# A change to a kernel

A Trainium2 kernel in Tile for eight cores. Each change is traced through the code before it is run; then its result is given, and at the end why.

## The inputs

From the reference program:

~~~python
D_MODEL = 1024
BATCH = 1
SEQ = 1024
DEPTH = 1
CHUNK = 64
Q_BLOCK = 128
HEAD_DIM = 64
FOX_HEADS = 8
SB_HEADS = 8
FOX_WIDTH = FOX_HEADS * HEAD_DIM
SB_WIDTH = SB_HEADS * HEAD_DIM
MIX_WIDTH = FOX_WIDTH + SB_WIDTH
IN_SPLITS = (FOX_WIDTH, FOX_WIDTH, FOX_WIDTH, FOX_WIDTH, FOX_HEADS,
             SB_WIDTH, SB_WIDTH, SB_WIDTH, SB_WIDTH)
IN_WIDTH = 4 * FOX_WIDTH + FOX_HEADS + 4 * SB_WIDTH
DEEPNORM_ALPHA = (2.0 * DEPTH) ** 0.25
DEEPNORM_BETA = (8.0 * DEPTH) ** -0.25
LN_EPS = 1e-5
kernel_name = "hybrid_fox_stickbreaking_deepnorm_adaln"
_drawn_inputs = setup_float32
def setup_float32(seed: int = 0) -> dict:
    key = jax.random.key(0)
    ks = jax.random.split(key, 16)
    x = jax.random.normal(ks[0], (BATCH, SEQ, D_MODEL), jnp.float32)
    c = jax.random.normal(ks[1], (BATCH, D_MODEL), jnp.float32)
    w_ada = jax.random.normal(ks[2], (DEPTH, D_MODEL, 3 * D_MODEL), jnp.float32) * (0.5 * D_MODEL ** -0.5)
    b_ada = 0.02 * jax.random.normal(ks[3], (DEPTH, 3 * D_MODEL), jnp.float32)
    col_scale = []
    for idx, w in enumerate(IN_SPLITS):
        is_value = idx in (2, 6)
        col_scale.append(jnp.full((w,), DEEPNORM_BETA if is_value else 1.0, jnp.float32))
    col_scale = jnp.concatenate(col_scale)
    w_in = jax.random.normal(ks[4], (DEPTH, D_MODEL, IN_WIDTH), jnp.float32) * (D_MODEL ** -0.5) * col_scale
    b_f = 2.0 + 0.5 * jax.random.normal(ks[5], (DEPTH, FOX_HEADS), jnp.float32)
    w_out = jax.random.normal(ks[6], (DEPTH, MIX_WIDTH, D_MODEL), jnp.float32) * (MIX_WIDTH ** -0.5) * DEEPNORM_BETA
    ln_g = 1.0 + 0.02 * jax.random.normal(ks[7], (DEPTH, D_MODEL), jnp.float32)
    ln_b = 0.02 * jax.random.normal(ks[8], (DEPTH, D_MODEL), jnp.float32)
    return {"x": x, "c": c, "w_ada": w_ada, "b_ada": b_ada, "w_in": w_in, "b_f": b_f,
            "w_out": w_out, "ln_g": ln_g, "ln_b": ln_b}
def setup_float32(seed=0):
    import zlib
    import numpy as np
    out = dict(_drawn_inputs(seed))
    spreads = {}
    factors = {'b_ada': 8.0, 'b_f': 64.0, 'ln_g': 8.19, 'ln_b': 8.56}
    for name, (base, spread) in spreads.items():
        noise = np.random.default_rng([zlib.crc32(name.encode()), seed]).standard_normal(out[name].shape)
        drawn = base * np.exp(spread * noise) if base else spread * noise
        out[name] = __import__('jax').numpy.asarray(drawn.astype(out[name].dtype))
    for name, factor in factors.items():
        out[name] = (out[name] * factor).astype(out[name].dtype)
    return out
def setup_inputs():
    return {k: jnp.asarray(v).astype(jnp.bfloat16) for k, v in setup_float32(0).items()}
~~~

## The kernel

This version passes the check below.

~~~python
import contextlib
from concourse import mybir
import concourse.bass as bass
from concourse import dve_ops
from concourse.libnrt import PhysicalAddress, get_dma_mask_from_physical, logical_to_physical_core_id
F32 = mybir.dt.float32
BF = mybir.dt.bfloat16
AF = mybir.ActivationFunctionType
ALU = mybir.AluOpType
ALPHA = 2.0 ** 0.25
EPS = 1e-5
NEG = -1e30
GROUPS = [list(range(8))]
PIECES = [(0, 512), (512, 768), (768, 1024)]
def input_shard_spec():
    cores = ("core_a", "core_b", "hbm")
    return {"c": (None, cores), "w_ada": (None, cores, None), "x": (None, cores, None)}
def kernel(tc, ins, outs):
    nc = tc.nc
    ET = mybir.EngineType
    with contextlib.ExitStack() as es:
        sb = es.enter_context(tc.sbuf_pool(name="sb", bufs=1))
        pa = es.enter_context(tc.psum_pool(name="pa", bufs=2))
        pb = es.enter_context(tc.psum_pool(name="pb", bufs=3))
        pc = es.enter_context(tc.psum_pool(name="pc", bufs=1))
        es.enter_context(tc.manual_schedule(engines={ET.PE, ET.Activation, ET.DVE, ET.SP, ET.Pool}))
        _body(tc, nc, ins, outs[0], sb, pa, pb, pc, es)
def _body(tc, nc, ins, out, sb, pa, pb, pc, es):
    x, c, w_ada, b_ada = ins["x"], ins["c"], ins["w_ada"], ins["b_ada"]
    w_in, b_f, w_out = ins["w_in"], ins["b_f"], ins["w_out"]
    ln_g, ln_b = ins["ln_g"], ins["ln_b"]
    V, A, G, PE, SP = nc.vector, nc.scalar, nc.gpsimd, nc.tensor, nc.sync
    def T(shape, dt, name):
        return sb.tile(shape, dt, name=name)
    def PA(name, dt=F32):
        return pa.tile([128, 2, 512], dt, name=name, tag="A")
    def PB(name, dt=F32):
        return pb.tile([128, 512], dt, name=name, tag="B")
    def PC(name, dt=F32):
        return pc.tile([128, 512], dt, name=name, tag="C")
    def after(ins_, on):
        tc.add_manual_dep(ins_.ins, on.ins.name,
                          mybir.DependencyInfo(mybir.DependencyClass.Sync, mybir.DependencyReason.DATA), reason="queue order")
    def mm(out_, lhsT, rhs, start, stop=True, skip=False, **kw):
        return PE.matmul(out_, lhsT=lhsT, rhs=rhs, start=start, stop=stop, skip_group_check=skip, **kw)
    ccol = T([128, 1], BF, "ccol")
    A.dma_start(out=ccol[:], in_=c[0:1, :].rearrange("o p -> p o"))
    xm = T([128, 1024], BF, "xm")
    for i in range(2):
        SP.dma_start(out=xm[:, i * 512:(i + 1) * 512], in_=x[0, :, i * 512:(i + 1) * 512])
    wa = T([128, 3072], BF, "wa")
    A.dma_start(out=wa[:, 1024:2048], in_=w_ada[0, :, 1024:2048])
    bada = T([24, 128], BF, "bada")
    A.dma_start(out=bada[:], in_=b_ada[0].rearrange("(t p) -> t p", p=128))
    W = T([128, 8, 513], BF, "W")
    goff = {0: (0, 2056), 1: (512, 2568), 2: (1536, 3592), 3: (1024, 3080)}
    def loadw(g, eng, id_):
        return [eng.dma_start(
            out=W[:, :, g * 128 + s * 64: g * 128 + (s + 1) * 64],
            in_=w_in[0, :, bass.ds(id_ * 64 + goff[g][s], 64)].rearrange("(t p) c -> p t c", p=128)) for s in range(2)]
    pid = SP.partition_id()
    loadw(3, SP, pid)
    SP.dma_start(out=W[:, :, 512:513], in_=w_in[0, :, bass.ds(pid + 2048, 1)].rearrange("(t p) c -> p t c", p=128))
    loadw(0, SP, pid)
    pieces = []
    for i, (a0, a1) in enumerate(PIECES):
        R = (a1 - a0) // 8
        nt = 128 // R
        pieces.append(dict(i=i, a0=a0, a1=a1, w=a1 - a0, h=a0 // 512, nj=a1 // 128, R=R, nt=nt, cw=1024 // nt,
                           Y=T([128, a1 - a0], BF, f"Y{i}"), ya=T([128, 8, R], BF, f"ya{i}"),
                           gat=T([128, 8, 1024 // nt], BF, f"gat{i}")))
    allcol = T([128, 8, 8], F32, "allcol")
    allsh = T([128, 8, 8], F32, "allsh")
    xd = nc.dram_tensor("xd", [8, 128, 1024], BF)
    allgate = T([128, 8, 8], F32, "allgate")
    uT = [T([128, 8, 2, 128], BF, f"uT{h}") for h in range(4)]
    bufs = [allcol, allgate] + uT + [p["ya"] for p in pieces] + [p["gat"] for p in pieces] + [allsh, xd]
    SH, XD = len(bufs) - 2, len(bufs) - 1
    idb = T([128, 128], BF, "idb")
    G.memset(idb[:], 0.0)
    G.affine_select(idb[:], idb[:], pattern=[[-1, 128]], compare_op=ALU.not_equal, fill=1.0, base=0, channel_multiplier=1)
    mh = T([128, 1], F32, "mh")
    G.memset(mh[:], -0.5)
    cx = es.enter_context(tc.collective(replica_groups=GROUPS, shared_outs=[b_[:] for b_ in bufs], sems=len(bufs)))
    def exchange(k, src, **pat):
        n_ = cx.remote_dma_broadcast_einops(bufs[k][:] if not 2 <= k < 6 else bufs[k][:].rearrange("p r t s -> p r (t s)"),
                                            src, remote_sem=cx.sems[k], **pat)
        return lambda: cx.wait_inc(cx.sems[k], n_, acquire=[bufs[k][:]])
    wrm = T([128, 512], BF, "wrm")
    V.memset(wrm[:], 0.0)
    qa = T([128, 1024], BF, "qa")
    ka = T([128, 1024], BF, "ka")
    qf = T([128, 1024], BF, "qf")
    kf = T([128, 1024], BF, "kf")
    qs = T([128, 1024], BF, "qs")
    ks = T([128, 1024], BF, "ks")
    VV = T([128, 8, 128], BF, "VV")
    for t_ in (ks[0:64, :], qf[64:128, :], kf[64:128, :]):
        V.memset(t_, 0.0)
    def warm(n, name):
        d_ = PA(name)[:, 0, :]
        for _ in range(n):
            mm(d_, wrm[:, 0:128], wrm[:], True)
    th = T([128, 1], F32, "th")
    cs = T([128, 1], BF, "cs")
    A.activation(th[:], ccol[:], AF.Tanh, scale=0.5)
    ones64 = T([128, 64], BF, "ones64")
    G.memset(ones64[:], 1.0)
    selS = T([128, 8, 32], BF, "selS")
    G.memset(selS[:], 1.0)
    G.affine_select(selS[:], selS[:], pattern=[[1, 8], [-1, 32]], compare_op=ALU.is_gt, fill=0.0, base=0, channel_multiplier=0)
    ML = T([128, 8, 128], BF, "ML")
    NL = T([128, 8, 128], BF, "NL")
    ctri = T([128, 128], F32, "ctri")
    onesf = T([128, 128], F32, "onesf")
    idf = T([128, 128], F32, "idf")
    selN = T([128, 128], BF, "selN")
    for t_, v_ in ((ML, 0.0), (NL, 0.0)):
        G.memset(t_[:].rearrange("p a b -> p (a b)").bitcast(F32), v_)
    for t_, v_ in ((ctri, 1.0), (onesf, 1.0), (idf, 0.0)):
        G.memset(t_[:], v_)
    G.memset(selN[64:96, :], 0.0)
    G.memset(selN[96:128, :], 1.0)
    st = T([128, 2, 6], F32, "st")
    mv = T([128, 2], F32, "mv")
    for i in range(2):
        V.bn_stats(st[:, i, :], xm[:, i * 512:(i + 1) * 512])
    V.scalar_tensor_tensor(cs[:], th[:], 1.0, ccol[:], op0=ALU.add, op1=ALU.mult)
    V.bn_aggr(mv[:], st[:].rearrange("p a b -> p (a b)"))
    ve1 = T([128, 1], F32, "ve1")
    rs1 = T([128, 1], F32, "rs1")
    V.tensor_scalar(ve1[:], mv[:, 1:2], EPS, None, op0=ALU.add)
    G.tensor_tensor(rs1[:], ve1[:], mh[:], op=ALU.pow)
    pm = PC("pm")
    for j in range(8, 16):
        mm(pm[:, j:j + 1], wa[:, j * 128:(j + 1) * 128], cs[:], j == 8, skip=True)
    warm(2, "warmt")
    nmr = T([128, 1], F32, "nmr")
    xn = T([128, 1024], BF, "xn")
    xnT = [T([128, 256], BF, f"xnT{h}") for h in range(4)]
    V.scalar_tensor_tensor(nmr[:], mv[:, 0:1], -1.0, rs1[:], op0=ALU.mult, op1=ALU.mult)
    A.activation(xn[:, 512:1024], xm[:, 512:1024], AF.Identity, bias=nmr[:, 0:1], scale=rs1[:, 0:1])
    V.tensor_scalar(xn[:, 0:256], xm[:, 0:256], mv[:, 0:1], rs1[:, 0:1], op0=ALU.subtract, op1=ALU.mult)
    colS, colH, colG = (T([128, 8], F32, f"col{k}") for k in range(3))
    colop = V.tensor_scalar(colS[:], pm[:, 8:16], 0.5, None, op0=ALU.mult)
    V.tensor_scalar(xn[:, 256:512], xm[:, 256:512], mv[:, 0:1], rs1[:, 0:1], op0=ALU.subtract, op1=ALU.mult)
    rcv_col = exchange(0, colS[:], repeat="R p f -> S p R f")
    rcv_u = []
    for h in range(4):
        tp = PB(f"tp{h}", BF)
        for t in range(2):
            PE.transpose(tp[:, t * 128:(t + 1) * 128], xn[:, (h * 2 + t) * 128:(h * 2 + t + 1) * 128], idb[:])
        ev = V.tensor_copy(xnT[h][:], tp[:, 0:256])
        rcv_u.append(exchange(2 + h, xnT[h][:], repeat="R p f -> S p R f"))
        if h == 0:
            after(SP.dma_start(out=wa[:, 0:1024], in_=w_ada[0, :, 0:1024]), ev)
    tpc = PC("tpc", BF)
    PE.transpose(tpc[:, 0:24], bada[:], idb[0:24, 0:24])
    bT = T([128, 24], F32, "bT")
    V.tensor_copy(bT[:], tpc[:, 0:24])
    def xrows():
        xf = xd.rearrange("r p c -> (r p) c")
        for p in pieces:
            R, cw = p["R"], p["cw"]
            for e in range(p["nt"]):
                SP.dma_start(out=p["xr"][e * R:(e + 1) * R, :], in_=xf[bass.ds(pid * R + p["a0"], R), e * cw:(e + 1) * cw])
    rcv_col()
    for r_ in rcv_u:
        r_()
    msum = T([128, 16], F32, "msum")
    V.tensor_reduce(msum[:, 8:16], allcol[:].rearrange("p r j -> p j r"), axis=mybir.AxisListType.X, op=ALU.add)
    sc1 = T([128, 8], F32, "sc1")
    V.scalar_tensor_tensor(sc1[:], msum[:, 8:16], 1.0, bT[:, 8:16], op0=ALU.add, op1=ALU.add)
    shT = T([128, 8], BF, "shT")
    Wm = T([128, 8, 513], BF, "Wm")
    def scalew(lo, hi, ts=range(8)):
        return [V.tensor_scalar(Wm[:, t, lo:hi], W[:, t, lo:hi], sc1[:, t:t + 1], None, op0=ALU.mult) for t in ts]
    bias = T([128, 3], F32, "bias")
    def biasof(gk):
        bp = PC(f"bp{gk}")
        for t in range(8):
            mm(bp[:, 0:1], W[:, t, gk * 128:(gk + 1) * 128], shT[:, t:t + 1], t == 0, t == 7)
        V.tensor_copy(bias[:, gk:gk + 1], bp[:, 0:1])
    warm(5, "warm1")
    scalew(384, 513)
    scq = scalew(0, 128)
    for ins_ in loadw(1, SP, pid):
        after(ins_, scq[4])
    bfc = T([128, 1], BF, "bfc")
    SP.dma_start(out=bfc[:], in_=b_f[0:1, bass.ds(pid, 1)].to_broadcast([128, 1]))
    marks = {}
    wo = T([128, 8, 1024], BF, "wo")
    lng, lnb = {}, {}
    for p in pieces:
        i, R, nt, cw = p["i"], p["R"], p["nt"], p["cw"]
        p["xr"] = T([128, cw], BF, f"xr{i}")
        if R not in lng:
            lng[R] = T([128, cw], BF, f"lng{R}")
            lnb[R] = T([128, cw], BF, f"lnb{R}")
    wv = w_out[0].rearrange("(s r d) c -> s d r c", s=2, d=64)
    def late():
        after(SP.dma_start(out=wa[:, 2048:3072], in_=w_ada[0, :, 2048:3072]), marks["colH"])
        loadw(2, SP, pid)
        SP.dma_start(out=wo[0:64, :, :], in_=wv[0])
    def later():
        after(SP.dma_start(out=wo[64:128, :, :], in_=wv[1]), marks["colG"])
        for R in lng:
            nt, cw = 128 // R, 1024 * R // 128
            for e in range(nt):
                SP.dma_start(out=lng[R][e * R:(e + 1) * R, :], in_=ln_g[0:1, e * cw:(e + 1) * cw].to_broadcast([R, cw]))
                SP.dma_start(out=lnb[R][e * R:(e + 1) * R, :], in_=ln_b[0:1, e * cw:(e + 1) * cw].to_broadcast([R, cw]))
    def shift():
        V.tensor_reduce(msum[:, 0:8], allsh[:].rearrange("p r j -> p j r"), axis=mybir.AxisListType.X, op=ALU.add)
        V.tensor_tensor(shT[:], msum[:, 0:8], bT[:, 0:8], op=ALU.add)
    vb = T([128, 129], F32, "vb")
    qs8 = T([128, 1], F32, "qs8")
    def biases():
        bp = PC("bp")
        for t in range(8):
            mm(bp[:, 0:129], shT[:, t:t + 1].to_broadcast([128, 128]), W[:, t, 384:513], t == 0, skip=True)
        for t in range(8):
            mm(bp[:, 132:133], W[:, t, 0:128], shT[:, t:t + 1], False, skip=True)
        V.tensor_copy(vb[:], bp[:, 0:129])
        V.tensor_copy(bias[:, 0:1], bp[:, 132:133])
        V.tensor_scalar(qs8[:], bias[:, 0:1], 0.125, None, op0=ALU.mult)
    mF = T([128, 128], BF, "mF")
    mS = T([128, 128], BF, "mS")
    idn = T([128, 128], BF, "idn")
    hA = T([128, 128], BF, "hA")
    hB = T([128, 128], BF, "hB")
    ntri = T([128, 128], BF, "ntri")
    pairM = {R: T([128, 128], F32, f"pairM{R}") for R in lng}
    pairN = {R: T([128, 128], F32, f"pairN{R}") for R in lng}
    epc = {R: T([128, 1], F32, f"epc{R}") for R in lng}
    V.memset(qs[0:64, :], 0.0)
    for R, m_ in epc.items():
        V.memset(m_[:], EPS / (ALPHA * ALPHA) * 1024 * R / 128)
    zer = T([128, 8], F32, "zer")
    V.memset(zer[:], 0.0)
    nlx = T([128, 8], F32, "nlx")
    V.memset(nlx[:, 0:1], 0.0)
    V.memset(ML[:, :, 98:101], -1.0)
    V.memset(NL[:, :, 96:98], 1.0)
    for t_, v_ in [(idn, 0.0), (hA, 0.0), (hB, 0.0), (mF, 0.0), (mS, 0.0), (ntri, -1.0)] + [(m_, 0.0) for m_ in pairM.values()]:
        V.memset(t_[:], v_)
    ks8 = ks[0:32, :].rearrange("p (b k) -> p b k", b=8)
    G.affine_select(ks8, ks8, pattern=[[-1, 8], [0, 128]], compare_op=ALU.not_equal, fill=-1.0, base=0, channel_multiplier=1)
    G.affine_select(ctri[:], ctri[:], pattern=[[1, 128]], compare_op=ALU.is_ge, fill=0.0, base=0, channel_multiplier=-1)
    G.affine_select(idn[:], idn[:], pattern=[[-1, 128]], compare_op=ALU.not_equal, fill=-1.0, base=0, channel_multiplier=1)
    G.affine_select(selN[96:128, :], selN[96:128, :], pattern=[[0, 128]], compare_op=ALU.is_ge, fill=0.0, base=-2, channel_multiplier=1)
    G.affine_select(selN[96:128, :], selN[96:128, :], pattern=[[0, 128]], compare_op=ALU.is_ge, fill=0.0, base=4, channel_multiplier=-1)
    tpre = T([128, 1], F32, "tpre")
    A.activation(tpre[:], mh[:], AF.Softplus)
    BIG, SM, HU = 1e25, 1e-10, 1e12
    pm2 = PC("pm2")
    def shiftcol():
        for j in range(8):
            mm(pm2[:, j:j + 1], wa[:, j * 128:(j + 1) * 128], cs[:], j == 0, skip=True)
        marks["colH"] = V.tensor_scalar(colH[:], pm2[:, 0:8], 0.5, None, op0=ALU.mult)
        return exchange(SH, colH[:], repeat="R p f -> S p R f")
    def put(t_, base, cm, fill, op=ALU.not_equal, step=1):
        G.affine_select(t_, t_, pattern=[[step, 128]], compare_op=op, fill=fill, base=base, channel_multiplier=cm)
    put(hA[0:64, :], 0, -2, BIG)
    put(hA[0:64, :], -1, -2, 1.0)
    put(hB[0:64, :], 1, 2, -HU, ALU.is_ge, -1)
    put(hB[0:64, :], -1, -2, -SM)
    put(hA[64:128, :], 0, -2, 1.0)
    put(hA[64:128, :], -1, -2, BIG)
    put(hB[64:128, :], -1, -2, -HU, ALU.is_ge, 1)
    put(hB[64:128, :], -1, -2, -SM)
    vp = [PB(f"vp{b}") for b in range(3)]
    def vmm(ts):
        for sti in range(8):
            b, i = divmod(sti, 3)
            for t in ts:
                mm(vp[b][:, i * 129:(i + 1) * 129], uT[t // 2][:, sti, t % 2, :], Wm[:, t, 384:513], t == 0 and i == 0, skip=True)
    QK0 = PA("qk0")
    def qk0(ts):
        for t in ts:
            for h in range(2):
                mm(QK0[:, h, :], Wm[:, t, 0:128], uT[t // 2][:, 4 * h:4 * h + 4, t % 2, :], t == 0, t == 7)
    def scaleact(lo, hi, ts):
        for t in ts:
            A.activation(Wm[:, t, lo:hi], W[:, t, lo:hi], AF.Identity, scale=sc1[:, t:t + 1])
    negb = T([128, 1], F32, "negb")
    for tq in range(4):
        vmm(range(2 * tq, 2 * tq + 2))
        if tq == 2:
            shiftcol()()
            late()
        qk0(range(2 * tq, 2 * tq + 2))
    scalew(128, 256, range(4))
    scaleact(128, 256, range(4, 8))
    shift()
    biases()
    V.scalar_tensor_tensor(negb[:], bfc[:], -1.0, vb[:, 128:129], op0=ALU.mult, op1=ALU.subtract)
    nlf = T([128, 8], F32, "nlf")
    for b in range(3):
        n = 3 if b < 2 else 2
        v3 = vp[b][:, 0:n * 129].rearrange("p (a b) -> p a b", b=129)
        A.activation(nlf[:, b * 3:b * 3 + n], v3[:, :, 128], AF.Softplus, bias=negb[:], scale=-1.0)
    def vadd(b):
        n = 3 if b < 2 else 2
        v3 = vp[b][:, 0:n * 129].rearrange("p (a b) -> p a b", b=129)
        V.tensor_tensor(VV[:, b * 3:b * 3 + n, :], v3[:, :, 0:128],
                        vb[:, 0:128].rearrange("p (o c) -> p o c", o=1).to_broadcast([128, n, 128]), op=ALU.add)
    V.tensor_tensor_scan(nlx[:, 1:8], nlf[:, 0:7], zer[:, 0:7], 0.0, op0=ALU.add, op1=ALU.add)
    nfp = PC("nfp")[:, 0:8]
    r1 = T([128, 8], F32, "nr1")
    r2 = T([128, 8], F32, "nr2")
    vadd(0)
    vadd(1)
    vadd(2)
    k0 = PA("k0")
    kt = {0: k0[:, 0, :]}
    def kmm(h, ts):
        if h not in kt:
            kt[h] = PC("k1")[:]
        for t in ts:
            mm(kt[h], Wm[:, t, 128:256], uT[t // 2][:, 4 * h:4 * h + 4, t % 2, :], t == 0, t == 7)
    kmm(0, range(0, 4))
    mm(nfp, ctri[:], nlf[:], True, False)
    mm(nfp, onesf[:], nlx[:], False, True)
    kmm(0, range(4, 8))
    V.tensor_copy(NL[:, :, 98], nfp)
    V.tensor_tensor(r1[:], nfp, NL[:, :, 98], op=ALU.subtract)
    V.tensor_copy(NL[:, :, 99], r1[:])
    V.tensor_tensor(r2[:], r1[:], NL[:, :, 99], op=ALU.subtract)
    V.tensor_copy(NL[:, :, 100], r2[:])
    A.activation(qa[:, 512:1024], QK0[:, 1, :], AF.Identity, bias=qs8[:, 0:1], scale=0.125)
    V.tensor_scalar(qa[:, 0:512], QK0[:, 0, :], bias[:, 0:1], 0.125, op0=ALU.add, op1=ALU.mult)
    G.affine_select(mF[:], mF[:], pattern=[[1, 128]], compare_op=ALU.is_ge, fill=NEG, base=0, channel_multiplier=-1)
    G.affine_select(mS[:], mS[:], pattern=[[1, 128]], compare_op=ALU.is_gt, fill=NEG, base=0, channel_multiplier=-1)
    G.affine_select(ntri[:], ntri[:], pattern=[[-1, 128]], compare_op=ALU.is_ge, fill=0.0, base=0, channel_multiplier=1)
    G.affine_select(idf[:], idf[:], pattern=[[-1, 128]], compare_op=ALU.not_equal, fill=1.0, base=0, channel_multiplier=1)
    def nfrow(h):
        np_ = PB(f"nr{h}")
        for b in range(4):
            mm(np_[:, b * 128:(b + 1) * 128], NL[:, 4 * h + b, :], idb[:], True)
        A.copy(kf[96:101, h * 512:(h + 1) * 512], np_[96:101, :])
    nfb = T([128, 1024], F32, "nfb")
    def nfbc(h):
        nbp = PB(f"nbp{h}")
        mm(nbp[:], selN[64:128, :], kf[64:128, h * 512:(h + 1) * 512], True)
        A.copy(nfb[:, h * 512:(h + 1) * 512], nbp[:])
    ms = k0[:, 1, :]
    for gk in (1, 2):
        for t in range(8):
            mm(ms[:, gk - 1:gk], W[:, t, gk * 128:(gk + 1) * 128], shT[:, t:t + 1], gk == 1 and t == 0, skip=True)
    for j in range(8):
        mm(ms[:, 2 + j:3 + j], wa[:, (16 + j) * 128:(17 + j) * 128], cs[:], False, skip=True)
    marks["colG"] = V.tensor_scalar(colG[:], ms[:, 2:10], 0.5, None, op0=ALU.mult)
    V.tensor_copy(bias[:, 1:3], ms[:, 0:2])
    V.tensor_scalar(ka[:, 0:512], kt[0], bias[:, 1:2], None, op0=ALU.add)
    rcv_gate = exchange(1, colG[:], repeat="R p f -> S p R f")
    later()
    G.tensor_copy(qf[0:64, :], qa[0:64, :])
    G.tensor_copy(qs[64:128, :], qa[64:128, :])
    nfrow(0)
    nfrow(1)
    kmm(1, range(0, 4))
    nfbc(0)
    gsum = T([128, 8], F32, "gsum")
    gT = T([128, 8], BF, "gT")
    gall = T([128, 1024], BF, "gall")
    wg = T([128, 8, 4, 258], BF, "wg")
    wsum = T([128, 8], F32, "wsum")
    wmean = T([128, 8], F32, "wmean")
    wm2 = T([128, 2, 8], BF, "wm2")
    def gatev():
        rcv_gate()
        V.tensor_reduce(gsum[:], allgate[:].rearrange("p r j -> p j r"), axis=mybir.AxisListType.X, op=ALU.add)
        V.tensor_tensor(gsum[:], gsum[:], bT[:, 16:24], op=ALU.add)
        V.tensor_scalar(gT[:], gsum[:], 0.5 / ALPHA, None, op0=ALU.mult)
    def gateall():
        gtp = PA("gtp")
        for r in range(8):
            mm(gtp[:, r // 4, (r % 4) * 128:(r % 4 + 1) * 128], gT[:, r:r + 1].to_broadcast([128, 128]), idb[:], True)
        A.copy(gall[:], gtp[:].rearrange("p a b -> p (a b)"))
        for p in pieces:
            G.memset(p["gat"][:].rearrange("p r c -> p (r c)").bitcast(F32), 0.0)
        for R, m_ in pairM.items():
            nt = 128 // R
            for k in range(-(nt - 1), nt):
                G.affine_select(m_[:], m_[:], pattern=[[-1, 128]], compare_op=ALU.not_equal, fill=1.0 / 1024, base=k * R, channel_multiplier=1)
            G.tensor_scalar(pairN[R][:], m_[:], -1.0, None, op0=ALU.mult)
    def wgv(rs_):
        for r in rs_:
            V.custom_op(dve_ops.TENSOR_TENSOR_REDUCE, out=wg[:, r, :, 0:256], in0=wo[:, r, :].rearrange("p (e c) -> p e c", e=4),
                        in1=gall[:].rearrange("p (e c) -> p e c", e=4), s0=0.0, s1=1.0, accum_out=wsum[:, r:r + 1])
    def wgm():
        V.tensor_scalar(wmean[:], wsum[:], -1.0 / 1024, None, op0=ALU.mult)
        V.tensor_copy(wm2[:, 0, :], wmean[:])
        V.tensor_tensor(wm2[:, 1, :], wmean[:], wm2[:, 0, :], op=ALU.subtract)
        for z in range(2):
            V.tensor_copy(wg[:, :, :, 256 + z], wm2[:, z, :].rearrange("p (r o) -> p r o", o=1).to_broadcast([128, 8, 4]))
    def xsums():
        for p in pieces:
            p["xs"] = T([128, 1], F32, f"xs{p['i']}")
            xj = T([128, p["cw"]], BF, f"xj{p['i']}")
            A.activation(xj[:], p["xr"][:], AF.Identity, accum_out=p["xs"][:])
    gb = [T([128, 512], F32, f"gb{h}") for h in range(2)]
    gs = [T([128, 512], F32, f"gs{h}") for h in range(2)]
    gp = {}
    def gmm(h, ts):
        if ts[0] == 0:
            gp[h] = PC(f"gp{h}")
        for t in ts:
            mm(gp[h][:], Wm[:, t, 256:384], uT[t // 2][:, 4 * h:4 * h + 4, t % 2, :], t == 0, t == 7)
        if ts[-1] == 7:
            if h == 0:
                A.activation(gb[h][:], gp[h][:], AF.Identity, bias=bias[:, 2:3])
            else:
                V.tensor_scalar(gb[h][:], gp[h][:], bias[:, 2:3], None, op0=ALU.add)
    L = {}
    mcol = T([128, 8, 2], F32, "mcol")
    junk = [T([128, 512], BF, f"junk{i}") for i in range(2)]
    def first(*two):
        zt = PA(f"z1_{two[0][2]}_{two[0][3]}")
        act = []
        for n_, (i, kc, h, j) in enumerate(two):
            n1 = min(512, (i + 1) * 128 - kc * 512)
            q0, q1 = max(j * 128, h * 512), (h + 1) * 512
            n2 = q1 - q0
            sp = PB(f"s1_{i}_{kc}")
            zp = zt[:, n_, :]
            mm(sp[:, 0:n1], qa[0:64, i * 128:(i + 1) * 128], ka[0:64, kc * 512:kc * 512 + n1], True)
            mm(zp[:, 0:n2], ka[64:128, j * 128:(j + 1) * 128], qa[64:128, q0:q1], True)
            if kc * 512 + n1 == (i + 1) * 128:
                mm(sp[:, n1 - 128:n1], hA[0:64, :], hB[0:64, :], False, skip=True)
            if q0 == j * 128:
                mm(zp[:, 0:128], hA[64:128, :], hB[64:128, :], False, skip=True)
            s0 = -3.0e38 if kc == 0 else mcol[:, i, 0:1]
            V.custom_op(dve_ops.TENSOR_TENSOR_REDUCE_ADD_MAX, out=junk[kc][:, 0:n1], in0=sp[:, 0:n1], in1=nfb[:, kc * 512:kc * 512 + n1],
                        s0=s0, s1=1.0, accum_out=mcol[:, i, kc:kc + 1])
            act.append((h, j, n2, zp))
        for h, j, n2, zp in act:
            L[(h, j)] = T([128, n2], BF, f"L_{h}_{j}")
            A.activation(L[(h, j)][:], zp[:, 0:n2], AF.Softplus)
    def msplit(h):
        m = mcol[:, 4 * h:4 * h + 4, h]
        r1_ = T([128, 4], F32, f"r1_{h}")
        mlv = ML[:, 4 * h:4 * h + 4, :]
        V.tensor_copy(mlv[:, :, 96], m)
        V.tensor_tensor(r1_[:], m, mlv[:, :, 96], op=ALU.subtract)
        V.tensor_copy(mlv[:, :, 97], r1_[:])
    def mrow(h, eng=A.copy):
        mp = PB(f"mp{h}")
        for b in range(4):
            mm(mp[:, b * 128:(b + 1) * 128], ML[:, 4 * h + b, :], idn[:], True)
        eng(qf[96:101, h * 512:(h + 1) * 512], mp[96:101, :])
    def suffix(h, eng=A.copy):
        sp = PC(f"suf{h}") if h == 0 else PB(f"suf{h}")
        js = list(range(0 if h == 0 else 1, 4 * h + 4))
        started = set()
        for j in js:
            lo = max(j * 128 - h * 512, 0)
            for e in range(2):
                l2 = max(lo, e * 256)
                if l2 < (e + 1) * 256:
                    mm(sp[e * 64:e * 64 + 32, l2 - e * 256:256], selS[:, j, :], L[(h, j)][:, l2 - lo:(e + 1) * 256 - lo],
                       e not in started, skip=True, tile_position=(0, e * 64))
                    started.add(e)
        for e in range(2):
            eng(qs[0:8, h * 512 + e * 256:h * 512 + (e + 1) * 256], sp[e * 64:e * 64 + 8, 0:256])
    p0 = [(0, 0, 0, 3), (1, 0, 0, 2), (2, 0, 0, 1), (3, 0, 0, 0)]
    p1 = [(4, 0, 1, 0), (4, 1, 1, 7), (5, 0, 1, 1), (5, 1, 1, 6), (6, 0, 1, 2), (6, 1, 1, 5), (7, 0, 1, 3), (7, 1, 1, 4)]
    first(p0[0], p0[1])
    gatev()
    scalew(256, 384)
    kmm(1, range(4, 8))
    A.activation(ka[:, 512:1024], kt[1], AF.Identity, bias=bias[:, 1:2])
    G.tensor_copy(kf[0:64, :], ka[0:64, :])
    G.tensor_copy(ks[64:128, :], ka[64:128, :])
    exchange(XD, xm[:], repeat="R p f -> S R p f")()
    xrows()
    nfbc(1)
    first(p0[2], p0[3])
    msplit(0)
    gmm(0, range(0, 4))
    first(p1[0], p1[1])
    gateall()
    gmm(0, range(4, 8))
    first(p1[2], p1[3])
    suffix(0)
    first(p1[4], p1[5])
    mrow(0)
    gmm(1, range(0, 4))
    first(p1[6], p1[7])
    msplit(1)
    def scores(p, j):
        i, h = p["i"], p["h"]
        q0, q1 = max(j * 128, p["a0"]), p["a1"]
        n = q1 - q0
        diag = q0 == j * 128
        if j == 0:
            p["ofs"] = PB(f"ofs{i}")
            p["shared"] = p["w"] <= 256
            p["rs"] = p["ofs"][:, 256:512] if p["shared"] else PB(f"rs{i}")[:, :]
        sp = PA(f"se_{i}_{j}")
        lo = q0 - max(j * 128, h * 512)
        mm(sp[:, 0, 0:n], kf[:, j * 128:(j + 1) * 128], qf[:, q0:q1], True)
        mm(sp[:, 1, 0:n], ks[:, j * 128:(j + 1) * 128], qs[:, q0:q1], True)
        mm(sp[:, 1, 0:n], ntri[:], L[(h, j)][:, lo:lo + n], False, skip=True)
        if diag and p is pieces[-1]:
            mm(sp[:, 0, 0:128], idb[:], mF[:], False, skip=True)
            mm(sp[:, 1, 0:128], idb[:], mS[:], False, skip=True)
        Pw = T([128, 2, n], BF, f"Pw_{i}_{j}")
        A.activation(Pw[:], sp[:, :, 0:n], AF.Exp)
        if diag and p is not pieces[-1]:
            G.affine_select(Pw[:, :, 0:128], Pw[:, :, 0:128], pattern=[[-1, 2], [1, 128]], compare_op=ALU.is_ge, fill=0.0,
                            base=0, channel_multiplier=-1)
        p[j] = Pw
    def pv(p, j):
        Pw = p[j]
        lo, wd = max(j * 128, p["a0"]) - p["a0"], p["w"]
        ofs, rs = p["ofs"], p["rs"]
        for b in range(lo // 128, wd // 128):
            mm(rs[:, b:b + 1], Pw[:, 0, b * 128 - lo:(b + 1) * 128 - lo], ones64[:, 0:1], j == 0 and b == 0, skip=True)
        st_ = j == 0 and not p["shared"]
        mm(ofs[0:64, lo:wd], VV[:, j, 0:64], Pw[:, 0, :], st_, skip=True)
        mm(ofs[64:128, lo:wd], VV[:, j, 64:128], Pw[:, 1, :], st_, skip=True)
    def fin1(p):
        i, nb = p["i"], p["w"] // 128
        rc = p["rc"] = T([128, nb], F32, f"rc{i}")
        V.reciprocal(rc[:], p["rs"][:, 0:nb])
        if p is not pieces[-1]:
            hl = p["rhl"] = T([128, 2, nb], BF, f"rhl{i}")
            V.tensor_copy(hl[:, 0, :], rc[:])
            V.tensor_tensor(hl[:, 1, :], rc[:], hl[:, 0, :], op=ALU.subtract)
    def fin2(p):
        i, wd, h = p["i"], p["w"], p["h"]
        go = p["a0"] - h * 512
        gg = gs[h]
        rb = PB("rbl") if p is pieces[-1] else p["rs"]
        for b in range(wd // 128):
            ob = rb[0:64, b * 128:(b + 1) * 128]
            if p is pieces[-1]:
                mm(ob, p["rc"][:, b:b + 1].to_broadcast([128, 64]), idf[:], True)
            else:
                for z in range(2):
                    mm(ob, p["rhl"][:, z, b:b + 1].to_broadcast([128, 64]), idb[:], z == 0, z == 1)
        if p is pieces[-1]:
            V.tensor_tensor(gg[0:64, go:go + wd], p["ofs"][0:64, 0:wd], gg[0:64, go:go + wd], op=ALU.mult)
            V.tensor_tensor(p["Y"][64:128, :], p["ofs"][64:128, 0:wd], gg[64:128, go:go + wd], op=ALU.mult)
            p["last"] = V.tensor_tensor(p["Y"][0:64, :], rb[0:64, 0:wd], gg[0:64, go:go + wd], op=ALU.mult)
        else:
            V.tensor_tensor(gg[0:64, go:go + wd], rb[0:64, 0:wd], gg[0:64, go:go + wd], op=ALU.mult)
            V.tensor_tensor(p["Y"][:], p["ofs"][:, 0:wd], gg[:, go:go + wd], op=ALU.mult)
        exchange(6 + i, p["Y"][:].rearrange("p (s f) -> p s f", s=8), rearrange="R P S F -> S P R F")()
    def outproj(p, mid=None):
        i, R, nt, cw = p["i"], p["R"], p["nt"], p["cw"]
        op = p["op"] = PB(f"op{i}") if p is pieces[-1] else PC(f"op{i}")
        vt = p["vt"] = PB(f"vt{i}") if p is pieces[0] else PA(f"vt{i}")[:, 0, :]
        wide = cw == 512
        mn = p["mn"] = vt[:, 1:3] if wide else op[:, 256:258]
        mm(vt[:, 0:1], pairM[R][:], epc[R][:], True, skip=True)
        mm(op[:, 0:cw], idb[:], p["xr"][:], True, skip=True)
        mm(mn[:, 0:1], pairN[R][:], p["xs"][:], False, skip=True)
        for r in range(8):
            if r == 4 and mid is not None:
                mid()
            for e in range(nt):
                rows, kw = slice(e * R, (e + 1) * R), dict(skip=True, tile_position=(0, e * R))
                if wide:
                    mm(op[rows, 0:512], p["ya"][:, r, :], wg[:, r, 2 * e:2 * e + 2, 0:256], False, **kw)
                else:
                    mm(op[rows, 0:258], p["ya"][:, r, :], wg[:, r, e, :], False, **kw)
        if wide:
            for r in range(8):
                for e in range(nt):
                    mm(mn[e * R:(e + 1) * R, :], p["ya"][:, r, :], wg[:, r, 0, 256:258], False, skip=True, tile_position=(0, e * R))
    def ln2a(p):
        i, cw, op = p["i"], p["cw"], p["op"]
        nm = p["nm"] = T([128, 1], F32, f"nm{i}")
        V.reduce_sum(nm[:], p["mn"], axis=mybir.AxisListType.X)
        sq = T([128, cw], F32, f"sq{i}")
        s2 = p["s2"] = T([128, 1], F32, f"sxx{i}")
        A.activation(sq[:], op[:, 0:cw], AF.Square, bias=nm[:, 0:1], accum_out=s2[:])
    def ln2v(p):
        mm(p["vt"][:, 0:1], pairM[p["R"]][:], p["s2"][:], False, skip=True)
    def ln2b(p):
        i, R, cw, op, vt, nm = p["i"], p["R"], p["cw"], p["op"], p["vt"], p["nm"]
        rs2 = T([128, 1], F32, f"rs2{i}")
        va = T([128, 1], F32, f"va{i}")
        if p is pieces[0]:
            V.tensor_copy(va[:], vt[:, 0:1])
            G.tensor_tensor(rs2[:], va[:], mh[:], op=ALU.pow)
        else:
            V.reciprocal(va[:], vt[:, 0:1])
            A.activation(rs2[:], va[:], AF.Sqrt)
        t1 = T([128, cw], F32, f"t1{i}")
        V.scalar_tensor_tensor(t1[:], op[:, 0:cw], nm[:, 0:1], lng[R][:], op0=ALU.add, op1=ALU.mult)
        if p is pieces[1]:
            ln2a(pieces[2])
        res = T([128, cw], BF, f"res{i}")
        V.scalar_tensor_tensor(res[:], t1[:], rs2[:, 0:1], lnb[R][:], op0=ALU.mult, op1=ALU.add)
        gather(p, res)
    def store(p, dep=None):
        R, nt = p["R"], p["nt"]
        ov = out[0, p["a0"]:p["a1"], :].rearrange("(r w) (e c) -> e w r c", r=8, e=nt)
        for e in range(nt):
            eng = A if p is pieces[-1] and e % 2 else SP
            d_ = eng.dma_start(out=ov[e], in_=p["gat"][e * R:(e + 1) * R, :, :])
            if dep is not None:
                after(d_, dep)
    def gather(p, res):
        k = 6 + len(pieces) + p["i"]
        for arm in tc.SwitchCoreId([mybir.EngineType.Pool], n=128):
            rank = arm.logical % 8
            phys = [logical_to_physical_core_id(arm.logical - rank + r, arm.node_id_4, trn_type="TRN2") for r in range(8)]
            cx.remote_dma(bufs[k][:, rank, :], res[:], remote_sem=cx.sems[k], pid=PhysicalAddress.from_phys(phys[0]).pnc,
                          routing_id=arm.pa.rid, dma_engine_mask=get_dma_mask_from_physical(arm.pa.phys, phys[0]))
            if rank == 0:
                cx.wait_inc(cx.sems[k], sum(bin(get_dma_mask_from_physical(q, phys[0])).count("1") for q in phys), acquire=[bufs[k][:]])
    def tanhs(h):
        tg = T([128, 512], F32, f"tg{h}")
        A.activation(tg[:], gb[h][:], AF.Tanh, scale=0.5)
        V.scalar_tensor_tensor(gs[h][:], tg[:], 1.0, gb[h][:], op0=ALU.add, op1=ALU.mult)
    units = [(p, j) for p in pieces for j in range(p["nj"])]
    todo = {}
    def at(idx, f, *a_):
        todo.setdefault(idx, []).append((f, a_))
    at(0, wgv, range(0, 2))
    at(1, mrow, 1, V.tensor_copy)
    at(1, suffix, 1, V.tensor_copy)
    at(1, wgv, range(2, 3))
    at(1, gmm, 1, range(4, 8))
    at(2, tanhs, 0)
    at(3, wgv, range(3, 4))
    at(4, tanhs, 1)
    at(5, wgv, range(4, 5))
    at(6, xsums)
    for k in range(3):
        at(8 + k, wgv, range(5 + k, 6 + k))
    at(10, wgm)
    idx = 0
    while idx < len(units) + 2 or any(k >= idx for k in todo):
        if idx < len(units):
            scores(*units[idx])
        if idx % 2 == 1:
            for u in (idx - 3, idx - 2):
                if 0 <= u < len(units):
                    p, j = units[u]
                    pv(p, j)
                    if j == p["nj"] - 1:
                        fin1(p)
                        tail = p is pieces[-1]
                        at(idx if tail else idx + 2, fin2, p)
                        if tail:
                            pA, pB, pC = pieces
                            sqw = T([128, 1], F32, "sqw")
                            A.activation(sqw[:], mh[:], AF.Sqrt, scale=-1.0)
                            at(idx, lambda: store(pA, pC["last"]))
                            at(idx, outproj, pB)
                            at(idx, ln2a, pB)
                            at(idx, outproj, pC, lambda: ln2v(pB))
                            at(idx, ln2b, pB)
                            at(idx, lambda: store(pB, pC["last"]))
                            at(idx, ln2v, pC)
                            at(idx, ln2b, pC)
                            at(idx, store, pC)
                        elif p is pieces[0]:
                            at(idx + 7, outproj, p)
                            at(idx + 8, ln2a, p)
                            at(idx + 9, ln2v, p)
                            at(idx + 9, ln2b, p)
        for f, a_ in todo.pop(idx, []):
            f(*a_)
        idx += 1
~~~

## The check

Each version is built for the chip and then run in the instruction-level simulator with its race detector on. The run must end, and the outputs must be finite and agree with the reference within bounds. A version can fail by a data race, a semaphore race, a deadlock, NaN or inf, wrong values, a read of memory that it has not written, or a refusal by the build. The simulator fills memory that was never written with NaN and refuses most reads of bytes that still belong to an earlier tile. Tile gives a tile its slot at its first write; tiles of one tag take their slots in the order in which the code first writes them, while other ready work may be reordered; a deadlock over slots is found when the kernel is built.

## Change 1, to the kernel above

~~~diff
--- before.py
+++ after.py
@@ -74,7 +74,8 @@
     xd = nc.dram_tensor("xd", [8, 128, 1024], BF)
     allgate = T([128, 8, 8], F32, "allgate")
     uT = [T([128, 8, 2, 128], BF, f"uT{h}") for h in range(4)]
-    bufs = [allcol, allgate] + uT + [p["ya"] for p in pieces] + [p["gat"] for p in pieces] + [allsh, xd]
+    gat2 = T([128, 8, 256], BF, "gatx")
+    bufs = [allcol, allgate] + uT + [p["ya"] for p in pieces] + [p["gat"] for p in pieces] + [gat2, allsh, xd]
     SH, XD = len(bufs) - 2, len(bufs) - 1
     idb = T([128, 128], BF, "idb")
     G.memset(idb[:], 0.0)
@@ -305,9 +306,6 @@
         V.tensor_tensor(VV[:, b * 3:b * 3 + n, :], v3[:, :, 0:128],
                         vb[:, 0:128].rearrange("p (o c) -> p o c", o=1).to_broadcast([128, n, 128]), op=ALU.add)
     V.tensor_tensor_scan(nlx[:, 1:8], nlf[:, 0:7], zer[:, 0:7], 0.0, op0=ALU.add, op1=ALU.add)
-    nfp = PC("nfp")[:, 0:8]
-    r1 = T([128, 8], F32, "nr1")
-    r2 = T([128, 8], F32, "nr2")
     vadd(0)
     vadd(1)
     vadd(2)
@@ -318,17 +316,6 @@
             kt[h] = PC("k1")[:]
         for t in ts:
             mm(kt[h], Wm[:, t, 128:256], uT[t // 2][:, 4 * h:4 * h + 4, t % 2, :], t == 0, t == 7)
-    kmm(0, range(0, 4))
-    mm(nfp, ctri[:], nlf[:], True, False)
-    mm(nfp, onesf[:], nlx[:], False, True)
-    kmm(0, range(4, 8))
-    V.tensor_copy(NL[:, :, 98], nfp)
-    V.tensor_tensor(r1[:], nfp, NL[:, :, 98], op=ALU.subtract)
-    V.tensor_copy(NL[:, :, 99], r1[:])
-    V.tensor_tensor(r2[:], r1[:], NL[:, :, 99], op=ALU.subtract)
-    V.tensor_copy(NL[:, :, 100], r2[:])
-    A.activation(qa[:, 512:1024], QK0[:, 1, :], AF.Identity, bias=qs8[:, 0:1], scale=0.125)
-    V.tensor_scalar(qa[:, 0:512], QK0[:, 0, :], bias[:, 0:1], 0.125, op0=ALU.add, op1=ALU.mult)
     G.affine_select(mF[:], mF[:], pattern=[[1, 128]], compare_op=ALU.is_ge, fill=NEG, base=0, channel_multiplier=-1)
     G.affine_select(mS[:], mS[:], pattern=[[1, 128]], compare_op=ALU.is_gt, fill=NEG, base=0, channel_multiplier=-1)
     G.affine_select(ntri[:], ntri[:], pattern=[[-1, 128]], compare_op=ALU.is_ge, fill=0.0, base=0, channel_multiplier=1)
@@ -343,6 +330,9 @@
         nbp = PB(f"nbp{h}")
         mm(nbp[:], selN[64:128, :], kf[64:128, h * 512:(h + 1) * 512], True)
         A.copy(nfb[:, h * 512:(h + 1) * 512], nbp[:])
+    kmm(0, range(8))
+    A.activation(qa[:, 512:1024], QK0[:, 1, :], AF.Identity, bias=qs8[:, 0:1], scale=0.125)
+    V.tensor_scalar(qa[:, 0:512], QK0[:, 0, :], bias[:, 0:1], 0.125, op0=ALU.add, op1=ALU.mult)
     ms = k0[:, 1, :]
     for gk in (1, 2):
         for t in range(8):
@@ -356,10 +346,20 @@
     later()
     G.tensor_copy(qf[0:64, :], qa[0:64, :])
     G.tensor_copy(qs[64:128, :], qa[64:128, :])
+    nfp = PB("nfp")[:, 0:8]
+    mm(nfp, ctri[:], nlf[:], True, False)
+    mm(nfp, onesf[:], nlx[:], False, True)
+    r1 = T([128, 8], F32, "nr1")
+    r2 = T([128, 8], F32, "nr2")
+    V.tensor_copy(NL[:, :, 98], nfp)
+    V.tensor_tensor(r1[:], nfp, NL[:, :, 98], op=ALU.subtract)
+    V.tensor_copy(NL[:, :, 99], r1[:])
+    V.tensor_tensor(r2[:], r1[:], NL[:, :, 99], op=ALU.subtract)
+    V.tensor_copy(NL[:, :, 100], r2[:])
+    kmm(1, range(0, 4))
     nfrow(0)
     nfrow(1)
-    kmm(1, range(0, 4))
-    nfbc(0)
+    kmm(1, range(4, 8))
     gsum = T([128, 8], F32, "gsum")
     gT = T([128, 8], BF, "gT")
     gall = T([128, 1024], BF, "gall")
@@ -377,8 +377,8 @@
         for r in range(8):
             mm(gtp[:, r // 4, (r % 4) * 128:(r % 4 + 1) * 128], gT[:, r:r + 1].to_broadcast([128, 128]), idb[:], True)
         A.copy(gall[:], gtp[:].rearrange("p a b -> p (a b)"))
-        for p in pieces:
-            G.memset(p["gat"][:].rearrange("p r c -> p (r c)").bitcast(F32), 0.0)
+        for t_ in [p["gat"] for p in pieces] + [gat2]:
+            G.memset(t_[:].rearrange("p r c -> p (r c)").bitcast(F32), 0.0)
         for R, m_ in pairM.items():
             nt = 128 // R
             for k in range(-(nt - 1), nt):
@@ -465,10 +465,10 @@
             eng(qs[0:8, h * 512 + e * 256:h * 512 + (e + 1) * 256], sp[e * 64:e * 64 + 8, 0:256])
     p0 = [(0, 0, 0, 3), (1, 0, 0, 2), (2, 0, 0, 1), (3, 0, 0, 0)]
     p1 = [(4, 0, 1, 0), (4, 1, 1, 7), (5, 0, 1, 1), (5, 1, 1, 6), (6, 0, 1, 2), (6, 1, 1, 5), (7, 0, 1, 3), (7, 1, 1, 4)]
+    nfbc(0)
     first(p0[0], p0[1])
     gatev()
     scalew(256, 384)
-    kmm(1, range(4, 8))
     A.activation(ka[:, 512:1024], kt[1], AF.Identity, bias=bias[:, 1:2])
     G.tensor_copy(kf[0:64, :], ka[0:64, :])
     G.tensor_copy(ks[64:128, :], ka[64:128, :])
@@ -495,7 +495,7 @@
         diag = q0 == j * 128
         if j == 0:
             p["ofs"] = PB(f"ofs{i}")
-            p["shared"] = p["w"] <= 256
+            p["shared"] = p is pieces[1]
             p["rs"] = p["ofs"][:, 256:512] if p["shared"] else PB(f"rs{i}")[:, :]
         sp = PA(f"se_{i}_{j}")
         lo = q0 - max(j * 128, h * 512)
@@ -511,12 +511,15 @@
             G.affine_select(Pw[:, :, 0:128], Pw[:, :, 0:128], pattern=[[-1, 2], [1, 128]], compare_op=ALU.is_ge, fill=0.0,
                             base=0, channel_multiplier=-1)
         p[j] = Pw
-    def pv(p, j):
+    def pv(p, j, part):
         Pw = p[j]
         lo, wd = max(j * 128, p["a0"]) - p["a0"], p["w"]
         ofs, rs = p["ofs"], p["rs"]
-        for b in range(lo // 128, wd // 128):
-            mm(rs[:, b:b + 1], Pw[:, 0, b * 128 - lo:(b + 1) * 128 - lo], ones64[:, 0:1], j == 0 and b == 0, skip=True)
+        if part == 0:
+            for b in range(lo // 128, wd // 128):
+                mm(rs[:, b:b + 1], Pw[:, 0, b * 128 - lo:(b + 1) * 128 - lo], ones64[:, 0:1], not p.get("rsopen"), skip=True)
+                p["rsopen"] = True
+            return
         st_ = j == 0 and not p["shared"]
         mm(ofs[0:64, lo:wd], VV[:, j, 0:64], Pw[:, 0, :], st_, skip=True)
         mm(ofs[64:128, lo:wd], VV[:, j, 64:128], Pw[:, 1, :], st_, skip=True)
@@ -524,26 +527,21 @@
         i, nb = p["i"], p["w"] // 128
         rc = p["rc"] = T([128, nb], F32, f"rc{i}")
         V.reciprocal(rc[:], p["rs"][:, 0:nb])
-        if p is not pieces[-1]:
-            hl = p["rhl"] = T([128, 2, nb], BF, f"rhl{i}")
-            V.tensor_copy(hl[:, 0, :], rc[:])
-            V.tensor_tensor(hl[:, 1, :], rc[:], hl[:, 0, :], op=ALU.subtract)
+        hl = p["rhl"] = T([128, 2, nb], BF, f"rhl{i}")
+        V.tensor_copy(hl[:, 0, :], rc[:])
+        V.tensor_tensor(hl[:, 1, :], rc[:], hl[:, 0, :], op=ALU.subtract)
     def fin2(p):
         i, wd, h = p["i"], p["w"], p["h"]
         go = p["a0"] - h * 512
         gg = gs[h]
-        rb = PB("rbl") if p is pieces[-1] else p["rs"]
+        rb = p["rs"]
         for b in range(wd // 128):
             ob = rb[0:64, b * 128:(b + 1) * 128]
-            if p is pieces[-1]:
-                mm(ob, p["rc"][:, b:b + 1].to_broadcast([128, 64]), idf[:], True)
-            else:
-                for z in range(2):
-                    mm(ob, p["rhl"][:, z, b:b + 1].to_broadcast([128, 64]), idb[:], z == 0, z == 1)
+            for z in range(2):
+                mm(ob, p["rhl"][:, z, b:b + 1].to_broadcast([128, 64]), idb[:], z == 0, z == 1)
         if p is pieces[-1]:
-            V.tensor_tensor(gg[0:64, go:go + wd], p["ofs"][0:64, 0:wd], gg[0:64, go:go + wd], op=ALU.mult)
-            V.tensor_tensor(p["Y"][64:128, :], p["ofs"][64:128, 0:wd], gg[64:128, go:go + wd], op=ALU.mult)
-            p["last"] = V.tensor_tensor(p["Y"][0:64, :], rb[0:64, 0:wd], gg[0:64, go:go + wd], op=ALU.mult)
+            V.tensor_tensor(p["Y"][:], p["ofs"][:, 0:wd], gg[:, go:go + wd], op=ALU.mult)
+            p["last"] = V.tensor_tensor(p["Y"][0:64, :], rb[0:64, 0:wd], p["Y"][0:64, :], op=ALU.mult)
         else:
             V.tensor_tensor(gg[0:64, go:go + wd], rb[0:64, 0:wd], gg[0:64, go:go + wd], op=ALU.mult)
             V.tensor_tensor(p["Y"][:], p["ofs"][:, 0:wd], gg[:, go:go + wd], op=ALU.mult)
@@ -551,17 +549,23 @@
     def outproj(p, mid=None):
         i, R, nt, cw = p["i"], p["R"], p["nt"], p["cw"]
         op = p["op"] = PB(f"op{i}") if p is pieces[-1] else PC(f"op{i}")
-        vt = p["vt"] = PB(f"vt{i}") if p is pieces[0] else PA(f"vt{i}")[:, 0, :]
+        pl = pieces[-1]
+        vt = p["vt"] = pl["rs"][:, 500:503] if p is pieces[0] else PA(f"vt{i}")[:, 0, 0:3]
+        fresh = p is not pieces[0] or not pl.get("rsopen")
+        if p is pieces[0]:
+            pl["rsopen"] = True
+        tiles = [(slice(e * R, (e + 1) * R), dict(skip=True, tile_position=(0, e * R))) for e in range(nt)]
         wide = cw == 512
         mn = p["mn"] = vt[:, 1:3] if wide else op[:, 256:258]
-        mm(vt[:, 0:1], pairM[R][:], epc[R][:], True, skip=True)
-        mm(op[:, 0:cw], idb[:], p["xr"][:], True, skip=True)
-        mm(mn[:, 0:1], pairN[R][:], p["xs"][:], False, skip=True)
+        for rows, kw in tiles:
+            mm(op[rows, 0:cw], idb[:, rows], p["xr"][:], True, **kw)
+        for rows, kw in tiles:
+            mm(vt[rows, 0:1], pairM[R][:, rows], epc[R][:], fresh, **kw)
+            mm(mn[rows, 0:1], pairN[R][:, rows], p["xs"][:], False, **kw)
         for r in range(8):
             if r == 4 and mid is not None:
                 mid()
-            for e in range(nt):
-                rows, kw = slice(e * R, (e + 1) * R), dict(skip=True, tile_position=(0, e * R))
+            for e, (rows, kw) in enumerate(tiles):
                 if wide:
                     mm(op[rows, 0:512], p["ya"][:, r, :], wg[:, r, 2 * e:2 * e + 2, 0:256], False, **kw)
                 else:
@@ -577,8 +581,13 @@
         sq = T([128, cw], F32, f"sq{i}")
         s2 = p["s2"] = T([128, 1], F32, f"sxx{i}")
         A.activation(sq[:], op[:, 0:cw], AF.Square, bias=nm[:, 0:1], accum_out=s2[:])
+        t1 = p["t1"] = T([128, cw], F32, f"t1{i}")
+        V.scalar_tensor_tensor(t1[:], op[:, 0:cw], nm[:, 0:1], lng[p["R"]][:], op0=ALU.add, op1=ALU.mult)
     def ln2v(p):
-        mm(p["vt"][:, 0:1], pairM[p["R"]][:], p["s2"][:], False, skip=True)
+        R = p["R"]
+        for e in range(p["nt"]):
+            rows = slice(e * R, (e + 1) * R)
+            mm(p["vt"][rows, 0:1], pairM[R][:, rows], p["s2"][:], False, skip=True, tile_position=(0, e * R))
     def ln2b(p):
         i, R, cw, op, vt, nm = p["i"], p["R"], p["cw"], p["op"], p["vt"], p["nm"]
         rs2 = T([128, 1], F32, f"rs2{i}")
@@ -589,10 +598,7 @@
         else:
             V.reciprocal(va[:], vt[:, 0:1])
             A.activation(rs2[:], va[:], AF.Sqrt)
-        t1 = T([128, cw], F32, f"t1{i}")
-        V.scalar_tensor_tensor(t1[:], op[:, 0:cw], nm[:, 0:1], lng[R][:], op0=ALU.add, op1=ALU.mult)
-        if p is pieces[1]:
-            ln2a(pieces[2])
+        t1 = p["t1"]
         res = T([128, cw], BF, f"res{i}")
         V.scalar_tensor_tensor(res[:], t1[:], rs2[:, 0:1], lnb[R][:], op0=ALU.mult, op1=ALU.add)
         gather(p, res)
@@ -600,19 +606,25 @@
         R, nt = p["R"], p["nt"]
         ov = out[0, p["a0"]:p["a1"], :].rearrange("(r w) (e c) -> e w r c", r=8, e=nt)
         for e in range(nt):
-            eng = A if p is pieces[-1] and e % 2 else SP
-            d_ = eng.dma_start(out=ov[e], in_=p["gat"][e * R:(e + 1) * R, :, :])
+            last = p is pieces[-1]
+            src = gat2 if last and e >= nt // 2 else p["gat"]
+            eng = A if last and e % 2 else SP
+            d_ = eng.dma_start(out=ov[e], in_=src[e * R:(e + 1) * R, :, :])
             if dep is not None:
                 after(d_, dep)
     def gather(p, res):
         k = 6 + len(pieces) + p["i"]
+        parts = [(k, slice(0, 64)), (k + 1, slice(64, 128))] if p is pieces[-1] else [(k, slice(0, 128))]
         for arm in tc.SwitchCoreId([mybir.EngineType.Pool], n=128):
             rank = arm.logical % 8
             phys = [logical_to_physical_core_id(arm.logical - rank + r, arm.node_id_4, trn_type="TRN2") for r in range(8)]
-            cx.remote_dma(bufs[k][:, rank, :], res[:], remote_sem=cx.sems[k], pid=PhysicalAddress.from_phys(phys[0]).pnc,
-                          routing_id=arm.pa.rid, dma_engine_mask=get_dma_mask_from_physical(arm.pa.phys, phys[0]))
+            for k_, rows in parts:
+                cx.remote_dma(bufs[k_][rows, rank, :], res[rows, :], remote_sem=cx.sems[k_], pid=PhysicalAddress.from_phys(phys[0]).pnc,
+                              routing_id=arm.pa.rid, dma_engine_mask=get_dma_mask_from_physical(arm.pa.phys, phys[0]))
             if rank == 0:
-                cx.wait_inc(cx.sems[k], sum(bin(get_dma_mask_from_physical(q, phys[0])).count("1") for q in phys), acquire=[bufs[k][:]])
+                n_ = sum(bin(get_dma_mask_from_physical(q, phys[0])).count("1") for q in phys)
+                for k_, rows in parts:
+                    cx.wait_inc(cx.sems[k_], n_, acquire=[bufs[k_][:]])
     def tanhs(h):
         tg = T([128, 512], F32, f"tg{h}")
         A.activation(tg[:], gb[h][:], AF.Tanh, scale=0.5)
@@ -622,10 +634,10 @@
     def at(idx, f, *a_):
         todo.setdefault(idx, []).append((f, a_))
     at(0, wgv, range(0, 2))
+    at(0, gmm, 1, range(4, 8))
     at(1, mrow, 1, V.tensor_copy)
     at(1, suffix, 1, V.tensor_copy)
     at(1, wgv, range(2, 3))
-    at(1, gmm, 1, range(4, 8))
     at(2, tanhs, 0)
     at(3, wgv, range(3, 4))
     at(4, tanhs, 1)
@@ -639,10 +651,13 @@
         if idx < len(units):
             scores(*units[idx])
         if idx % 2 == 1:
-            for u in (idx - 3, idx - 2):
+            us = [u for u in (idx - 3, idx - 2) if 0 <= u < len(units)]
+            for u in us:
+                pv(*units[u], 0)
+            for u in us:
                 if 0 <= u < len(units):
                     p, j = units[u]
-                    pv(p, j)
+                    pv(p, j, 1)
                     if j == p["nj"] - 1:
                         fin1(p)
                         tail = p is pieces[-1]
@@ -656,6 +671,7 @@
                             at(idx, ln2a, pB)
                             at(idx, outproj, pC, lambda: ln2v(pB))
                             at(idx, ln2b, pB)
+                            at(idx, ln2a, pC)
                             at(idx, lambda: store(pB, pC["last"]))
                             at(idx, ln2v, pC)
                             at(idx, ln2b, pC)
~~~

### Trace

1. The hunks in order.
- `gat2` [128,8,256] BF joins `bufs` before `allsh, xd`.
- `nfp`, `r1` and `r2` leave their old place; `nfp` moves from tag C to tag B.
- `kmm(0)` becomes one run; the `qa` evacuations move behind it.
- The NL chain follows the `ms` work; both `kmm(1)` halves surround `nfrow`.
- `gateall` memsets `gat2` too.
- `nfbc(0)` moves to just before `first`.
- `shared` becomes true only for piece 1; `pv` gets parts and `rsopen`.
- `fin1` and `fin2` use the bf16 pair for piece 2 in `rs2`.
- `outproj` places piece 0's `vt` in `rs2[:, 500:503]` and tiles its matmuls by rows.
- `t1` moves to `ln2a`; `ln2v` is tiled.
- `store` and `gather` split piece 2 over two buffers and semaphores.
- `gmm(1, 4:8)` moves to trip 0, and `ln2a(pC)` to the tail list.

2. Buffer indices. `bufs` is 2 + 4 + 3 + 3 + 1 + 2 = 15 entries. `gat` of piece 2 is index 11, `gat2` 12, `allsh` 13, `xd` 14. `SH` = 13 and `XD` = 14 follow from `len(bufs) - 2` and `len(bufs) - 1`. In `gather`, k = 6 + 3 + 2 = 11 and k + 1 = 12, which is `gat2`. `sems=len(bufs)` gives 15, so neither semaphore is shared.

3. PC holds one slot: `bp`, then `k1`, `gp0`, `suf0`, `gp1`, `op0`, `op1`. Could `k1` block `gp0`? `k1` is finished by `kmm(1, range(4, 8))` and read by the `ka[:, 512:1024]` activation, which stands before `gmm(0, range(0, 4))` and needs nothing from it. `gp1` is finished at trip 0 and read by VectorE there; `op0` starts at trip 12. No cycle.

4. NL chain. PE order: `kmm(0)`, `ms`, two `nfp` matmuls, `kmm(1, 0:4)`, `nfrow`, `kmm(1, 4:8)`, `nfbc(0)`. VectorE order: `colG`, `bias`, `ka`, NL columns 98 to 100. `nfrow` needs NL, which needs only earlier PE work. `nfp` takes a tag B slot from `vp0..2`, whose readers are `nlf` and `vadd`, both earlier. `nfbc(0)` reads `kf[64:128, 0:512]`, zeroed at the start and filled at 96:101 by `nfrow`. `nfb` is therefore written before `first(p0[0], p0[1])` reads it.

5. PA has two slots, with `QK0` and `k0` live together. Does the late `qa` evacuation stop something ahead of it? It follows `kmm(0, range(8))`, which uses `k0`, and no third PA tile is written before `first`. `qf` and `qs` copies on GpSimd read `qa` afterwards. Closed.

6. Tag B in the loop, three slots. Units 0-3 are piece 0, 4-9 piece 1, 10-17 piece 2. First writes: `mp1`, `suf1` (trip 1), `rs0`, `ofs0` (trip 3), `ofs1` (trip 7), `rs2` (trip 12, through `vt`), `ofs2` (trip 13), `op2` (trip 19). `fin2` of piece 0 at trip 7 ends `rs0` and `ofs0`, so trip 12 has a free slot. `fin2` of piece 1 at trip 13 ends `ofs1`, so trip 19 has one for `op2` beside `rs2` and `ofs2`. `pl["rs"]` exists from `scores` of unit 10 at trip 10. No deadlock over slots.

7. Accumulation bits in `rs2`. At trip 12 `rsopen` is unset, so `fresh` is True for both row tiles (R = 64, partitions 0-63 and 64-127). The Trainium skill's PSUM page says that the first flag clears the bank only on the quadrants written, so the second tile's start spares the first's `mn`. `mn` with False finds clear bits and overwrites. Do the row sums then start wrongly? At trip 13 `rs[:, 0:1]` is written with False: columns 0 and 1 have clear bits, so overwrite, then add. `ln2v` at trip 14 adds to column 500, whose bit is still set, because no start comes into that bank until `fin2` of piece 2 at trip 19. That start overwrites `rs[0:64, 0:128]` after the reciprocal read columns 0:2; the b = 1 start clears bits but leaves b = 0's finished data.

8. Bits elsewhere. Piece 1: `rs1` is `ofs1[:, 256:512]`. Part 0 of unit 4 starts the bank once; unit 5's part 0 adds, then the `ofs` writes with `st_` False overwrite clear bits and later accumulate. Pieces 0 and 2 start `ofs` at j = 0, full width, on both partition halves. Trips 5, 11 and 19 each handle two units of one piece, so splitting parts never mixes pieces.

9. `rs2` bank is now read by VectorE (`mn`, `va`) while PE writes row sums. Is this a bank conflict? All accesses are to the one tile `rs2`, and Tile orders same-bank accesses of two engines within a tensor. The waits run forward: `ln2a` at 13 waits trip 13's PE work, `ln2v` at 14 waits `s2`. All column tiles have row position 0, so no different row tiles meet in a bank.

10. Row-tiled `outproj`. For R = 32, slices 0, 32, 64, 96 match `tile_position`. `pairM[:, rows]` yields exactly those output rows. All `op` starts precede the `mn` writes in `op[:, 256:258]`, so no start erases them. `vt1` and `vt2` are separate PA tiles; the score tiles are finished. The fp32 operands with a column tile position are new; the start partitions are legal ones by the TensorE page, and the Trainium skill does not say that fp32 is excluded.

11. `fin2` of piece 2: `Y = ofs * gg`, then `Y[0:64] = rb * Y[0:64]`. Each has one PSUM input. The unnormalised product is rounded to bf16 once more; a relative rounding, not a loss of range. `p["rhl"]` is now made for every piece before use. `idf` is only written, harmless.

12. `ln2a` sets `p["t1"]` before `ln2b` for all pieces: piece 0 at trips 13/14, pB and pC in the tail list, where `ln2a(pC)` follows `outproj(pC)` and precedes `ln2v(pC)`. `lng` was loaded by `later()`. ScalarE and VectorE both only read `op`; same-bank reads are ordered by the tracker.

13. `gather` of piece 2: each sender sends rows 0:64 to index 11 and 64:128 to index 12. Does each wait count right? Each semaphore receives one transfer per sender, and `n_` sums the masks' bits once per sender; 64 rows divide over 16 engines. `store` reads `gat` for e = 0, 1 (rows 0-63) and `gat2` for e = 2, 3 (rows 64-127), each acquired. On other cores the memset supplies `gat2`. The memset is early on Pool, long before piece 2's exchange that every sender must receive.

14. Space: about 187 KiB of large tiles including the 4 KiB of `gat2`, below the roughly 208 KiB usable.

15. No fault remains. The riskiest new access is piece 0's `vt` in the `rs2` bank; it is closed by `not p.get("rsopen")` together with `pl["rsopen"] = True`, which leave one start per quadrant before the final reads. Residual doubt lies in the fp32 column-tiled matmuls and the remote split. The forecast is a pass.

Verdict before the run: it passes the check (chance of passing: 80 in 100).

### Result

The version passed the check.

## Why change 1 passed

A near version read memory that it had not written, or went out of bounds:

~~~text
concourse.bass_interp.WorkerFailure: Worker process crashed during simulation: 1 (exit code 1), 2 (exit code 1), 3 (exit code 1), 4 (exit code 1), 5 (exit code 1), 6 (exit code 1), 7 (exit code 1), 8 (exit code 1)
Worker 1 raised RuntimeError: Attempt to read data for sbuf tensor nfb_510 (id: 95) accessed memory that's uninitialized
(The other workers' errors are in this exception's `raised`, and on stderr.)
~~~

From that version to this one:

~~~diff
--- before.py
+++ after.py
@@ -466,7 +466,7 @@
     p0 = [(0, 0, 0, 3), (1, 0, 0, 2), (2, 0, 0, 1), (3, 0, 0, 0)]
     p1 = [(4, 0, 1, 0), (4, 1, 1, 7), (5, 0, 1, 1), (5, 1, 1, 6), (6, 0, 1, 2), (6, 1, 1, 5), (7, 0, 1, 3), (7, 1, 1, 4)]
+    nfbc(0)
     first(p0[0], p0[1])
     gatev()
-    nfbc(0)
     scalew(256, 384)
     A.activation(ka[:, 512:1024], kt[1], AF.Identity, bias=bias[:, 1:2])
~~~

The near version broke at `nfb`. `first(p0[0], p0[1])` passes `in1=nfb[:, kc * 512:kc * 512 + n1]` to the ADD_MAX custom op. With kc = 0 and i = 0 and 1 it reads columns 0:128 and 0:256.

The only writer of columns 0:512 is `nfbc(0)`, through `A.copy(nfb[:, h * 512:(h + 1) * 512], nbp[:])`. Here it stands just before `first(p0[0], p0[1])`, so the read depends on that copy. `nfbc(0)` in turn reads `kf[64:128, ...]`, zeroed at the start and filled in rows 96:101 by `nfrow(0)`, which precedes it. `nfbc(1)` stands before the first kc = 1 read, in `first(p1[0], p1[1])`.

In the near version `nfbc(0)` came after `gatev()`, behind the first reader. Its message names tensor `nfb_510` as uninitialized. The instruction is not named, but only the ADD_MAX ops in `first` read `nfb`, and in that version the two of `first(p0[0], p0[1])` are the only ones that stand before the copy of their columns. The rule comes from the check's text, which refuses memory never written, and from the code's order: Tile tracks dependencies through access history, so an earlier-traced read gets no wait on a later-traced write. The starting kernel was protected by `nfbc(0)` right after `kmm(1, range(0, 4))`, before any `first`.

The trace in hindsight. The forecast was right. Step 4 decided it: it put the `nfb` write before its reader, the order whose loss broke the near version. Step 15 named another access, the shared `rs2` bank, as riskiest.

Step 4, "which needs only earlier PE work", is false: NL columns 98 to 100 are VectorE writes, and the `nfp` matmuls need ScalarE's `nlf` and VectorE's `nlx`; all are earlier, so the order stands. Step 11, "`idf` is only written", is false: its `affine_select` also reads `idf`; no later line uses it. Step 1, "the `qa` evacuations move behind it", is loose: they already stood behind both halves of `kmm(0)`, and what changed is that they now stand ahead of the NL chain.

The pass settles, for the simulator, the doubts over fp32 column-tiled matmuls, the split gather and the `rs2` bits. Step 13's memset order was argued loosely; the run reported no race. The chip was not run.

To carry over. When a helper call that fills a buffer is moved past other calls, find the first call that reads that column range and check that the writer still stands before it, for each half of the buffer.
